# A change to a kernel

A Trainium2 kernel in raw Bass for eight cores. Each change is traced through the code before it is run; then its result is given, and at the end why.

## The inputs

From the reference program:

~~~python
D_MODEL = 1024
BATCH = 1
SEQ = 1024
DEPTH = 2
DEC_BATCH = 8
DEC_SEQ = 4
PAST_LEN = 512
PAGE_SIZE = 128
N_A_LAYERS = DEPTH // 2
N_B_LAYERS = DEPTH - N_A_LAYERS
SSM_GROUP = 16
SSM_GROUPS = D_MODEL // SSM_GROUP
SSM_STATE = 64
DT_MIN = 0.001
DT_MAX = 0.1
N_HEADS = 8
HEAD_DIM = D_MODEL // (2 * N_HEADS)
V_DIM = 2 * HEAD_DIM
Q_DIM = N_HEADS * 2 * HEAD_DIM
KV_DIM = Q_DIM + N_HEADS * V_DIM
D_FF = 4 * D_MODEL
NUM_BUCKETS = 32
MAX_DISTANCE = 128
Q_BLOCK = 128
N_MOD = 6
ALPHA = (2.0 * DEPTH) ** 0.25
BETA = (8.0 * DEPTH) ** -0.25
LN_EPS = 1e-5
NEG_INF = -1e30
kernel_name = "yoco_s5_diffattn_decoder_step"
~~~

The reference program's inputs, by name, type and shape, before any split over the cores:

~~~text
x_prompt: float32 [1, 1024, 1024]
x_sample: float32 [8, 4, 1024]
state_ssm_re: float32 [1, 8, 64, 64]
state_ssm_im: float32 [1, 8, 64, 64]
cache_k: float32 [40, 128, 8, 2, 64]
cache_v: float32 [40, 128, 8, 128]
page_table: int32 [8, 4]
c_prompt: float32 [1, 1024]
c_sample: float32 [8, 1024]
rel_bias: float32 [32, 8]
w_ada: float32 [2, 1024, 6144]
b_ada: float32 [2, 6144]
ln_g: float32 [2, 2, 1024]
ln_b: float32 [2, 2, 1024]
ssm_lam_re: float32 [1, 64, 64]
ssm_lam_im: float32 [1, 64, 64]
ssm_log_dt: float32 [1, 64]
ssm_b_re: float32 [1, 64, 64, 16]
ssm_b_im: float32 [1, 64, 64, 16]
ssm_c_re: float32 [1, 64, 16, 64]
ssm_c_im: float32 [1, 64, 16, 64]
ssm_d: float32 [1, 1024]
ssm_w_glu_a: float32 [1, 1024, 1024]
ssm_w_glu_b: float32 [1, 1024, 1024]
w_ada_kv: float32 [1024, 2048]
b_ada_kv: float32 [2048]
w_kv: float32 [1024, 2048]
attn_w_q: float32 [1, 1024, 1024]
attn_lam: float32 [1, 4, 64]
attn_subln_g: float32 [1, 128]
attn_w_o: float32 [1, 1024, 1024]
mlp_w1: float32 [2, 1024, 4096]
mlp_w2: float32 [2, 4096, 1024]
~~~

## The kernel

This version passes the check below. Parts that the changes do not touch are left out, as marked.

~~~python
import math
from contextlib import ExitStack, contextmanager
import numpy as np
import concourse.bass as bass
from concourse import mybir
F32 = mybir.dt.float32
F32R = mybir.dt.float32r
I32 = mybir.dt.int32
ALU = mybir.AluOpType
ACT = mybir.ActivationFunctionType
P = 128
D = 1024
KT = D // P
SEQ = 1024
NCORES = 8
NB, ST = 1, 4
NS = 8
NT = SEQ + NS
OWN = SEQ // NCORES
OT = OWN + NS
NCH = 3
CH = NT // NCH
LASTP = SEQ - 2 * CH
NC2 = 1 + NB
G, GC, NP = 64, 16, 64
GB = P // GC
L = 8
NCK = SEQ // L
H, HD, VD = 8, 64, 128
DFF = 4096
# ... lines 31 to 37 stand in the diff
LAM_INIT = 0.8 - 0.6 * math.exp(-0.3)
NMOD = 14
WC = 256
# ... lines 41 to 47 left out
NPT = EIS + 1
# ... lines 49 to 55 left out
    def turn(self, i, per_turn, before=0):
# ... lines 57 to 92 left out
def params_block(nc, a, m):
    MAG = 12582912.0
    with ExitStack() as c:
        sb = lambda n, s, d=F32: c.enter_context(nc.sbuf_tensor(n, s, d, side="right"))
# ... lines 97 to 101 left out
        rows = sb("prows", [G, NPT, P])
# ... lines 103 to 113 left out
        S = lambda n: signal(n)
# ... lines 115 to 119 left out
        turned, turned_out, silu_half, dve_chain, relx_set = S("p_turned"), S("p_turned_out"), S("p_silu"), S("p_dve"), S("p_relx")
# ... lines 121 to 136 left out
        for half, (x, y) in enumerate((("ssm_c_re", "ssm_c_im"), ("ssm_c_im", "ssm_c_re"))):
# ... lines 138 to 141 left out
        for half, (x, y) in enumerate((("state_ssm_re", "state_ssm_im"), ("state_ssm_im", "state_ssm_re"))):
# ... lines 143 to 147 left out
        def _(sp):
# ... lines 149 to 166 left out
        def _(pool):
# ... lines 168 to 177 left out
            wide = lambda j: m.modt[:, j * KT:(j + 1) * KT, 1:NC2].to_broadcast([P, KT, ST])
# ... lines 179 to 185 left out
        def _(act):
# ... lines 187 to 199 left out
            for t in range(2 * KT):
                act.activation(m.modt[:, t, :], m.ps[:, 7, t * NC2:(t + 1) * NC2], ACT.Identity,
                               bias=m.bat[:, t:t + 1]).then_inc(mod_added, 1)
# ... lines 203 to 405 left out
    layer, first = divmod(2 * D + n * WC, 6 * D)
    w = a["w_ada"][layer] if layer < 2 else a["w_ada_kv"]
    return w.rearrange("(k p) n -> p k n", p=P)[:, :, first:first + WC]
def ssm_block(nc, a, m):
    with ExitStack() as c:
        sb = lambda n, s, d=F32: c.enter_context(nc.sbuf_tensor(n, s, d, side="right"))
        signal = c.enter_context(semaphores(nc))
        S = lambda n: signal(n)
# ... lines 414 to 430 left out
        before = sb("before", [P, GB, NCK + 1])
# ... lines 432 to 557 left out
        def _(pe):
            pe.sem_inc(g_turned, 1)
            pe.sem_inc(y_done, 1)
            bank = lambda b, g: m.ps[:, b + g // 4, (g % 4) * P:(g % 4 + 1) * P]
# ... lines 562 to 629 left out
        def _(v):
# ... lines 631 to 653 left out
            def turn(i, s, last):
# ... lines 655 to 662 left out
                banks = lambda b: m.ps[:, b:b + 2, :].rearrange("p u (g c) -> p (u g) c", c=NCK)
# ... lines 664 to 708 left out
class Stream:
    def __init__(self, nc, c, name):
        sb = lambda n, d=F32: c.enter_context(nc.sbuf_tensor(f"{name}_{n}", [P, 2, KT * WC], d))
        self.raw, self.hi, self.lo = sb("wraw"), sb("whi", F32R), sb("wlo", F32R)
# ... lines 713 to 735 stand in the diff
        return tuple(x[:, n % 2].rearrange("p (k n) -> p k n", k=k) for x in (self.hi, self.lo))
def three_pass(pe, out, lhs, rhs, first, last):
# ... lines 738 to 740 left out
def chunk(n):
    return slice(n * CH, (n + 1) * CH)
def gated_add(v, ch, m, src, gate, tile, n, free, tmp):
# ... lines 744 to 749 left out
    v.scalar_tensor_tensor(xt[:, n * CH:n * CH + w], src[:, 0:w], gp, xt[:, n * CH:n * CH + w],
                           ALU.mult, ALU.add).then_inc(free, 1)
# ... lines 752 to 755 left out
class Norm:
# ... lines 757 to 761 left out
    def work(self, m, i):
# ... lines 763 to 775 left out
    def variance(self, pe, m, i):
# ... lines 777 to 779 left out
        work = self.work(m, i)
# ... lines 781 to 797 left out
    def modulate(self, act, m, i):
        act.wait_ge(self.scaled, i + 1)
        width = LASTP if i == NCH - 1 else CH
        work = self.work(m, i)
        for k in range(KT):
            q = act.activation(work[:, k, 0:width], m.x[:, k, i * CH:i * CH + width], ACT.Identity,
                               scale=m.cs[:, self.n, k, 0:1], bias=m.cb[:, self.n, k, 0:1])
        q.then_inc(self.h_ready, 1)
        act.wait_ge(self.h_ready, i + 1)
        if i == NCH - 1:
            act.wait_ge(self.samples_ready, 1)
        act.copy(m.hhi[:, :, chunk(i)], work).then_inc(self.hi_ready, 1)
# ... lines 810 to 821 left out
def modulations(v, ch, m):
    tt, ts = v.tensor_tensor, v.tensor_scalar
# ... lines 824 to 830 left out
def coefficients(v, ch, m):
    tt, ts = v.tensor_tensor, v.tensor_scalar
# ... lines 833 to 840 left out
    ts(m.lna[:, 0:24], m.lnt[:, 0:24], ALPHA, None, ALU.mult)
    ts(m.lna[:, 32:56], m.lnt[:, 32:56], ALPHA, None, ALU.mult)
# ... lines 843 to 849 stand in the diff
    ch(q)
# ... lines 851 to 861 stand in the diff
        S = lambda n: signal("f_" + n)
        tmp = c.enter_context(nc.sbuf_tensor("f_tmp", [P, NS], F32, side="right"))
        sig, prod = m.pair[:, 0:2], m.pair[:, 2:4]
        relu, sq = m.pair[:, 0:2], m.pair[:, 2:4]
        pair_done, sig_ready, pair_out, x_done, glu_sums = S("pair"), S("sig"), S("pair_out"), S("x_done"), S("glu_sums")
        up_done, down_done, relu_ready, bank_free, hid_hi, hid_lo, mlp_sums, gained = (
# ... lines 868 to 874 stand in the diff
        LATE = (NMOD - 2) * KT
        xrows = m.kt[:].rearrange("p h t -> p (h t)")[:, 0:SEQ // P * D].rearrange("p (t f) -> p t f", f=D)
        tiles = [(m.xsum[0:ST, 0:D], a["x_sample"].rearrange("b t f -> (b t) f"), SEQ, ST)]
# ... lines 878 to 887 left out
        HK, TURNS, UP, DOWN = 4, DFF // (4 * P), 4 * NCH, KT * NCH
# ... lines 889 to 894 left out
        KV0 = W1 + 4 * TURNS
        khi, klo = m.kk[:, 0], m.kk[:, 1]
# ... lines 897 to 908 stand in the diff
        def pieces(n):
            if n < W1:
                return glu_halves(a, st, n)
            if n < KV0:
                e, j = divmod(n - W1, 4)
                if j < 2:
                    parts, src = KT, w1[:, :, e * HK * P + j * WC:e * HK * P + (j + 1) * WC]
# ... lines 916 to 923 stand in the diff
            st.load(sp, 0, pieces(0))
            for t, (dst, src, _, _) in enumerate(tiles):
                sp.dma_start(dst, src).then_inc(row_in[t], 16)
                if t == 3:
# ... lines 928 to 946 stand in the diff
            def add_up(order, g, x_in, count, summed):
                t, n = order[g]
                pool.wait_ge(x_in, count)
                if t == 0:
                    pool.tensor_copy(m.xsum[:, chunk(n)], m.x[:, 0, chunk(n)]).then_inc(summed, 1)
                else:
                    pool.wait_ge(summed, order.index((t - 1, n)) + 1)
                    pool.tensor_tensor(m.xsum[:, chunk(n)], m.xsum[:, chunk(n)], m.x[:, t, chunk(n)], ALU.add).then_inc(summed, 1)
# ... lines 955 to 960 left out
            def hidden_low(e, first, last):
                for g in range(first, last):
                    f, n = ups[e][g]
                    pool.wait_ge(hid_hi, e * UP + g + 1)
                    pool.tensor_tensor(klo[:, f, chunk(n)], sq[:, g % 2], khi[:, f, chunk(n)].bitcast(F32),
                                       ALU.subtract).then_inc(hid_lo, 1)
# ... lines 967 to 979 left out
            for e in range(TURNS):
                if e > 0:
                    st.cut_lo(pool, W1 + 4 * e + 1)
                half = up_end(e, 0)
# ... lines 984 to 986 left out
                st.cut_lo(pool, W1 + 4 * e + 3)
                if e < LAST:
                    st.cut_lo(pool, W1 + 4 * e + 4)
# ... lines 990 to 997 stand in the diff
                act.wait_ge(pair_done, p + 1)
                if p >= 2:
                    act.wait_ge(pair_out, p - 1)
                act.activation(sig[:, p % 2], m.ps[:, 2 * (p % 3) + 1, 0:CH], ACT.Sigmoid).then_inc(sig_ready, 1)
            def squares(e, first, last):
                for g in range(first, last):
                    f, n = ups[e][g]
                    act.wait_ge(up_done, e * UP + g + 1)
                    act.activation(relu[:, g % 2], m.ps[:, g % 6, 0:CH], ACT.Relu).then_inc(relu_ready, 1)
                    act.wait_ge(bank_free, e * TURN + g + 1)
                    act.copy(khi[:, f, chunk(n)], sq[:, g % 2]).then_inc(hid_hi, 1)
            def keep_rows(first, last):
                for t in range(first, last):
                    _, _, start, n = tiles[t]
# ... lines 1012 to 1038 left out
            for e in range(TURNS):
                if e > 0:
                    st.cut_hi(act, W1 + 4 * e + 1, down_done, e * DOWN)
                half = up_end(e, 0)
# ... lines 1043 to 1054 left out
            st.cut_hi(act, KV0 + 1, down_done, TURNS * DOWN)
            norm1.modulate(act, m, 1)
# ... lines 1057 to 1066 stand in the diff
            def gate(p):
                t, n = pairs[p]
                v.wait_ge(sig_ready, p + 1)
                v.tensor_tensor(prod[:, p % 2], m.ps[:, 2 * (p % 3), 0:CH], sig[:, p % 2], ALU.mult).then_inc(pair_out, 1)
                v.wait_ge(pair_out, p + 1)
                gated_add(v, ch, m, prod[:, p % 2], 2, t, n, x_done, tmp[:])
            def hidden(e, first, last):
                for g in range(first, last):
                    v.wait_ge(relu_ready, e * UP + g + 1)
                    if e * UP + g >= 2:
                        v.wait_ge(hid_lo, e * UP + g - 1)
                    v.scalar_tensor_tensor(sq[:, g % 2], m.ps[:, g % 6, 0:CH], 0.0, relu[:, g % 2], ALU.max,
                                           ALU.mult).then_inc(bank_free, 1)
            def add(e, first, last):
                for g in range(first, last):
                    t, n = downs[e][g]
                    v.wait_ge(down_done, e * DOWN + g + 1)
                    gated_add(v, ch, m, m.ps[:, g % 6, 0:CH], 5, t, n, bank_free, tmp[:])
# ... lines 1085 to 1107 stand in the diff
            v.wait_ge(m.stored, 64)
            modulations(v, ch, m)
            v.sem_inc(mods_read, 1)
# ... lines 1111 to 1156 left out
            norm1.low_dve(v, m, 2)
            ch(v.tensor_copy(m.xo[:], m.x[:, :, NT - OT:NT]))
# ... lines 1159 to 1172 stand in the diff
            def glu_half(p, j):
                t, n = pairs[p]
# ... lines 1175 to 1179 left out
                hi, lo = halves(st.hi[:, t % 2]), halves(st.lo[:, t % 2])
# ... lines 1181 to 1188 left out
            def bank(e, g):
# ... lines 1190 to 1206 left out
            def down(e, first, last):
                for g in range(first, last):
# ... lines 1209 to 1212 left out
                    for k in range(HK):
                        if t == 0:
                            pe.wait_ge(hid_lo, e * UP + ups[e].index((k, n)) + 1)
# ... lines 1216 to 1218 left out
            def turn_keys(n, first):
                for h in range(H):
                    q = pe.transpose(m.ps[0:n, 6 + h // 4, (h % 4) * P:(h % 4 + 1) * P], m.kt[:, h, first:first + n], m.ident[:])
                q.then_inc(turned, 1)
# ... lines 1223 to 1239 stand in the diff
                        x = (m.hhi, m.hlo)
                        ends = k == 0, k == KT - 1
                        if what == "k":
                            q = three_pass(pe, m.ps[:, g % 6, 0:CH], [y[:, k, cols_] for y in w], [y[:, k, chunk(ck)] for y in x], *ends)
# ... lines 1244 to 1251 stand in the diff
                pe.wait_ge(row_in[t], 16)
                if t >= BEFORE - 1:
# ... lines 1254 to 1301 left out
            project(0, 1)
            norm1.mean(pe, m, 2, mlp_sums, 3 * KT)
# ... lines 1304 to 1311 stand in the diff
        signal = c.enter_context(semaphores(nc))
        S = lambda n: signal("t_" + n)
        KB = SEQ // P
# ... lines 1315 to 1328 left out
        bd, bias = sb("bd", [P, 2, SEQ]), sb("bias", [P, 2, SEQ])
        lg = [[sb(f"lg{s}{k}", [P, SEQ]) for k in range(2)] for s in range(2)]
        wt = sb("wt", [P, 2, KB, P])
        mx, nmx, sums, rec = sb("mx", [P, 2, 2]), sb("nmx", [P, 2, 2]), sb("sums", [P, 2, 2]), sb("rec", [P, 2, 2])
# ... lines 1333 to 1341 left out
        chain = S("dve")
        blk = c.enter_context(nc.Block())
        ck = a["cache_k"].rearrange("n p h c d -> (n p) (h c d)")
# ... lines 1345 to 1354 left out
        def _(sp):
# ... lines 1356 to 1371 left out
        def _(pool):
# ... lines 1373 to 1382 left out
        def _(act):
# ... lines 1384 to 1413 left out
        def _(pe):
# ... lines 1415 to 1435 left out
            flat = qbd[:].rearrange("p h x -> p (h x)")
# ... lines 1437 to 1500 left out
        def _(v):
            ch = Chain(v, chain)
            tt, ts, stt = v.tensor_tensor, v.tensor_scalar, v.scalar_tensor_tensor
# ... lines 1504 to 1519 left out
            for half in range(2):
                part = slice(half * HD, (half + 1) * HD)
# ... lines 1522 to 1526 left out
            def half_bias(h, u):
                s, half = h % 2, slice(u * 512, (u + 1) * 512)
# ... lines 1529 to 1550 left out
            for h in range(H):
# ... lines 1552 to 1564 left out
                if h == S_AT:
# ... lines 1566 to 1571 left out
                    ts(smax[:, 2:3], smax[:, 1:2], -1.0, None, ALU.mult).then_inc(s_soft, 1)
                if h == S_AT + 1:
                    v.wait_ge(s_exp, 1)
                    ch(v.reciprocal(ssum[:, 1:2], ssum[:, 0:1]))
                    ts(ls[:], ls[:], ssum[:, 1:2], rowlam[:, 0:1], ALU.mult, ALU.mult).then_inc(s_norm, 1)
# ... lines 1577 to 1581 left out
            v.tensor_copy(m.o[:, :, OWN:OWN + ST], m.ps[:, 6, 0:HS].rearrange("p (h t) -> p h t", t=ST)).then_inc(pv_out, 1)
            v.wait_ge(pv_out, 1)
def layer_block(nc, a, m):
    with ExitStack() as c:
# ... lines 1586 to 1604 stand in the diff
        slots = [(wo[:, :, n * WC:(n + 1) * WC], KT) for n in range(D // WC)]
        slots += [(w1[:, :, n * WC:(n + 1) * WC], KT) for n in range(DFF // WC)]
# ... lines 1607 to 1645 stand in the diff
            sp.dma_start(a["o_y_sample"].rearrange("b t f -> (b t) f"), srows[:]).then_inc(m.stored, 16)
# ... lines 1647 to 1681 stand in the diff
            tt, ts, stt = v.tensor_tensor, v.tensor_scalar, v.scalar_tensor_tensor
            ch(ts(gain[:], m.lnt[:, 64:65], 1.0 - LAM_INIT, None, ALU.mult))
            ch(v.tensor_copy(from_head[:], m.ident[0:H, 0:H].rearrange("h (j o) -> h j o", o=1).to_broadcast([H, H, P])))
            v.wait_ge(deviated, 1)
            v.reciprocal(hstd[:], hstd[:]).then_inc(inverse, 1)
            v.wait_ge(spread, 1)
# ... lines 1688 to 1760 stand in the diff
            v.tensor_copy(srows[:], m.ps[0:ST, 4:6, :].rearrange("p u q -> p (u q)")).then_inc(copied, 1)
        @blk.tensor
        def _(pe):
# ... lines 1764 to 1819 stand in the diff
                q = pe.transpose(m.ps[0:ST, 4 + k // 4, (k % 4) * P:(k % 4 + 1) * P], m.xo[:, k, OWN:OWN + ST], m.ident[:])
            q.then_inc(turned, 1)
class Mem:
    pass
def program(nc, a):
    with ExitStack() as c:
        sb = lambda n, s, d=F32: c.enter_context(nc.sbuf_tensor(n, s, d))
        m = Mem()
        m.stored = c.enter_context(nc.semaphore("outputs_stored"))
        m.ps = c.enter_context(nc.psum_tensor("ps", [P, 8, 512], F32))
        m.ident, m.ones = sb("ident", [P, P]), sb("ones", [P, P])
        m.eps = sb("eps", [P, 1])
        m.comb, m.valid = sb("comb", [2 * H * ST, H * ST]), sb("valid", [P, NCK])
        m.modt, m.bat = sb("modt", [P, NMOD * KT, NC2]), sb("bat", [P, NMOD * KT])
        m.lnt, m.lna = sb("lnt", [P, 65]), sb("lna", [P, 64])
        m.cs, m.cb = sb("cs", [P, 4, KT, NC2]), sb("cb", [P, 4, KT, NC2])
        with ExitStack() as held, ExitStack() as keys:
            with ExitStack() as ch:
                with ExitStack() as c1:
# ... lines 1839 to 1847 left out
                    with nc.sbuf_tensor("arows", [NC2, 2, D], F32, side="right") as m.arows:
                        with nc.sbuf_tensor("wada", [P, 2 * NSL, KT, WC], F32, side="right") as m.wada:
                            params_block(nc, a, m)
                    m.hhi, m.hlo = (ch.enter_context(nc.sbuf_tensor(n, [P, KT, NT], F32R)) for n in ("hhi", "hlo"))
# ... lines 1852 to 1858 stand in the diff
                m.x = xv[:, 0:KT * NT].rearrange("p (k t) -> p k t", t=NT)
                m.xsum = xv[:, KT * NT:(KT + 1) * NT]
                m.v = xv[:, 0:(SEQ // P + 1) * D].rearrange("p (t f) -> p t f", f=D)
                m.kk = sbh(keys, "kk", [P, 2, H // 2, NT], F32R)
                m.kt = nc.alloc_sbuf_tensor_at("kt", [P, H, NT], F32, offset=nc.sbuf_top)
# ... lines 1864 to 1867 left out
            m.wo0 = held.enter_context(nc.sbuf_tensor("wo0", [P, KT * WC], F32))
# ... lines 1869 to 1890 left out
    own.update(c_valid=valid, c_keymask=keymask)
    return {name + "_in": np.ascontiguousarray(x) for name, x in own.items()}
def kernel(**inputs):
# ... lines 1894 to 1910 left out
    for name, _ in _OUTS:
        parts = [x["out_" + name] for x in r]
# ... lines 1913 to 1917 left out
~~~

## The check

Each version is built for the chip and then run in the instruction-level simulator with its race detector on. The run must end, and the outputs must be finite and agree with the reference within bounds. A version can fail by a data race, a semaphore race, a deadlock, NaN or inf, wrong values, a read of memory that it has not written, or a refusal by the build. The simulator fills memory that was never written with NaN and refuses most reads of bytes that still belong to an earlier tile.

## Change 1, to the kernel above

~~~diff
--- before.py
+++ after.py
@@ -31,7 +31,8 @@
 PAGE = 128
 PAST = 512
 NPG = PAST // PAGE
-RING, CUTS = 6, 4
+RING = 12
+TW = OWN + ST
 ALPHA = (2.0 * 2) ** 0.25
 LN_EPS = 1e-5
 NEG = -1e30
@@ -713,23 +714,27 @@
         signal = c.enter_context(semaphores(nc))
         self.landed = [signal(f"{name}_landed0"), signal(f"{name}_landed1")]
         self.hi_ready, self.lo_ready = signal(f"{name}_hi_ready"), signal(f"{name}_lo_ready")
-    def load(self, sp, n, pieces):
+    def load(self, sp, n, pieces, free=None, count=None):
         if n >= 2:
-            sp.wait_ge(self.lo_ready, n - 1)
+            sp.wait_ge(free or self.lo_ready, count or n - 1)
         for dst, src in pieces:
             sp.dma_start(dst, src).then_inc(self.landed[n % 2], 16)
     def landed_by(self, n):
         glu = min(n, KT - 2 + n % 2)
         return 32 * (glu // 2 + 1) + 16 * (n // 2 - glu // 2)
-    def cut_hi(self, act, n, done=None, count=None):
-        act.wait_ge(self.landed[n % 2], self.landed_by(n))
+    def cut_hi(self, act, n, done=None, count=None, slot=None):
+        slot = n if slot is None else slot
+        act.wait_ge(self.landed[slot % 2], self.landed_by(slot))
         if done is not None:
             act.wait_ge(done, count)
-        act.copy(self.hi[:, n % 2], self.raw[:, n % 2]).then_inc(self.hi_ready, 1)
-    def cut_lo(self, pool, n):
+        act.copy(self.hi[:, n % 2], self.raw[:, slot % 2]).then_inc(self.hi_ready, 1)
+    def cut_lo(self, pool, n, slot=None):
+        slot = n if slot is None else slot
         pool.wait_ge(self.hi_ready, n + 1)
-        pool.tensor_tensor(self.lo[:, n % 2], self.raw[:, n % 2], self.hi[:, n % 2].bitcast(F32),
+        pool.tensor_tensor(self.lo[:, n % 2], self.raw[:, slot % 2], self.hi[:, n % 2].bitcast(F32),
                            ALU.subtract).then_inc(self.lo_ready, 1)
+    def wait_landed(self, pe, slot):
+        pe.wait_ge(self.landed[slot % 2], self.landed_by(slot))
     def wait_cut(self, pe, n):
         pe.wait_ge(self.lo_ready, n + 1)
     def parts(self, n, k):
@@ -843,7 +848,7 @@
     v.tensor_copy(m.lna[:, 24:32], m.lnt[:, 24:32])
     ch(v.tensor_copy(m.lna[:, 56:64], m.lnt[:, 56:64]))
 def modulate(v, ch, m, dst, n, tiles=slice(0, KT)):
-    parts = ((0, slice(0, OWN)), (1, slice(OWN, OT)))
+    parts = ((0, slice(0, OWN)), (1, slice(OWN, TW)))
     wide = lambda x, b, w: x[:, n, tiles, b:b + 1].to_broadcast([P, tiles.stop - tiles.start, w])
     for b, cols in parts:
         q = v.tensor_tensor(dst[:, tiles, cols], m.xo[:, tiles, cols], wide(m.cs, b, cols.stop - cols.start), ALU.mult)
@@ -851,11 +856,6 @@
     for b, cols in parts:
         q = v.tensor_tensor(dst[:, tiles, cols], dst[:, tiles, cols], wide(m.cb, b, cols.stop - cols.start), ALU.add)
     return q
-def two_pass(pe, out, w, x, first, last):
-    pe.matmul(out, w[0], x, start=first, stop=False)
-    return pe.matmul(out, w[1], x, start=False, stop=last)
-def both(m, bank, banks=1):
-    return [m.ps[:, bank:bank + banks, h * OT:(h + 1) * OT] for h in range(2)]
 def first_layer_block(nc, a, m, st):
     with ExitStack() as c:
         signal = c.enter_context(semaphores(nc))
@@ -868,7 +868,7 @@
             S("up"), S("down"), S("relu"), S("free"), S("hid_hi"), S("hid_lo"), S("mlp_sums"), S("gained"))
         done, kv_free, half_added, values_in = S("done"), S("kv_free"), S("half"), S("values_in")
         turned, copied = S("turned"), S("copied")
-        modulated, rounded, own_cut, chain = S("modulated"), S("rounded"), S("own_cut"), S("dve")
+        modulated, chain = S("modulated"), S("dve")
         norm0, norm1 = Norm(S, "n0", 0, 3), Norm(S, "n1", 1, 0)
         rows_turned, rows_copied, pads, arows_in, arows_turned, mods_read = (
             S("rows_turned"), S("rows_copied"), S("pads"), S("arows_in"), S("arows_turned"), S("mods_read"))
@@ -897,12 +897,15 @@
         up_end = lambda e, half: max(g for g, (f, _) in enumerate(ups[e]) if f // 2 == half) + 1
         last_a = max(g for g, (t, _) in enumerate(downs[-1]) if t < KT // 2) + 1
         TT, KS, QS, TPS = SEQ // P + 1, D // WC, D // WC, WC // P
-        SLOTS = 2 * KS + QS
+        order = [("k", s) for s in range(KS)] + [(what, s) for s in range(KS) for what in ("q", "v")]
+        SLOTS = len(order)
+        place = {x: n for n, x in enumerate(order)}
+        cut_of = {n: KV0 + sum(what != "q" for what, _ in order[:n]) for n, (what, _) in enumerate(order) if what != "q"}
         groups = [(n, "k", t, ck) for ck in range(NCH) for n in range(2) for t in range(TPS)]
-        groups += [(n, "k", t, ck) for n in range(2, KS) for ck in range(NCH) for t in range(TPS)]
-        groups += [(n, "v", t, 0) for n in range(KS, 2 * KS) for t in range(TT)]
-        groups += [(n, "q", t, 0) for n in range(2 * KS, SLOTS) for t in range(TPS)]
+        groups += [(n, what, t, ck) for n, (what, _) in enumerate(order) if n >= 2
+                   for ck in range(NCH if what == "k" else 1) for t in range(TT if what == "v" else TPS)]
         end = [max(g for g, x in enumerate(groups) if x[0] == n) + 1 for n in range(SLOTS)]
+        first_q = groups.index((place["q", 0], "q", 0, 0))
         rows = m.v[:, TT - 1, :]
         cols = lambda w: w.rearrange("(k p) n -> p k n", p=P)
         w1, w2, wk, wq = cols(a["mlp_w1"][0]), cols(a["mlp_w2"][0]), cols(a["w_kv"]), cols(a["attn_w_q"][0])
@@ -916,8 +919,9 @@
                 else:
                     parts, src = HK, w2[:, e * HK:(e + 1) * HK, (j - 2) * 512:(j - 1) * 512]
             else:
-                w, s = (wk, n - KV0) if n < KV0 + 2 * KS else (wq, n - KV0 - 2 * KS)
-                parts, src = KT, w[:, :, s * WC:(s + 1) * WC]
+                what, s = order[n - KV0]
+                s += KS * (what == "v")
+                parts, src = KT, (wq if what == "q" else wk)[:, :, s * WC:(s + 1) * WC]
             return [(st.raw[:, n % 2].rearrange("p (k n) -> p k n", k=parts), src)]
         @blk.sync
         def _(sp):
@@ -928,19 +932,30 @@
                     for b in range(NC2):
                         sp.dma_start(arows[:, b, :], a["s_mod"][b].rearrange("(r f) -> r f", f=P)).then_inc(arows_in, 16)
                     st.load(sp, 1, pieces(1))
-            for n in range(2, KV0 + 2 * KS + 2):
+            def load_projection(n):
+                before = n - 2
+                if before < 0:
+                    st.load(sp, KV0 + n, pieces(KV0 + n))
+                elif order[before][0] == "q":
+                    st.load(sp, KV0 + n, pieces(KV0 + n), done, end[before])
+                else:
+                    st.load(sp, KV0 + n, pieces(KV0 + n), st.lo_ready, cut_of[before] + 1)
+            for n in range(2, KV0):
                 st.load(sp, n, pieces(n))
-            sp.wait_ge(kv_free, end[2 * KS - 1])
-            row = P - NS
-            sp.dma_start(a["o_v_sample"].rearrange("b t h e -> (b t) (h e)"), m.v[row:row + ST, TT - 1, :]).then_inc(m.stored, 16)
-            sp.dma_start(m.vn, m.v[row:row + ST, TT - 1, :]).then_inc(values_in, 16)
-            sp.dma_start(a["o_v_prompt"][0].rearrange("p h e -> p (h e)"), m.v[:, TT - 2, :]).then_inc(m.stored, 16)
-            for n in range(KV0 + 2 * KS + 2, KV0 + SLOTS):
-                st.load(sp, n, pieces(n))
+            for n in range(place["v", 0] + 2):
+                load_projection(n)
             sp.wait_ge(copied, 1)
             sp.dma_start(a["o_k_prompt"][0].rearrange("p h c d -> p (h c d)"), rows).then_inc(m.stored, 16)
             sp.wait_ge(copied, 2)
-            sp.dma_start(a["o_k_sample"].rearrange("b t h c d -> (b t) (h c d)"), rows[0:ST]).then_inc(m.stored, 16)
+            sp.dma_start(a["o_k_sample"].rearrange("b t h c d -> (b t) (h c d)"), m.tail[32:32 + ST]).then_inc(m.stored, 16)
+            for n in range(place["v", 0] + 2, SLOTS):
+                load_projection(n)
+            sp.wait_ge(kv_free, end[SLOTS - 1])
+            row = P - NS
+            sp.dma_start(m.vn, m.v[row:row + ST, TT - 1, :]).then_inc(values_in, 16)
+            sp.dma_start(a["o_v_sample"].rearrange("b t h e -> (b t) (h e)"), m.v[row:row + ST, TT - 1, :]).then_inc(m.stored, 16)
+            sp.dma_start(a["o_v_prompt"][0].rearrange("p h e -> p (h e)"), m.v[:, TT - 2, :]).then_inc(m.stored, 16)
+            sp.wait_ge(values_in, 16)
             sp.wait_ge(m.stored, 64 + 32 + 32)
         @blk.gpsimd
         def _(pool):
@@ -990,8 +1005,9 @@
             add_mlp(0, last_a)
             st.cut_lo(pool, KV0)
             add_mlp(last_a, DOWN)
-            for n in range(KV0 + 1, KV0 + SLOTS):
-                st.cut_lo(pool, n)
+            for n in range(1, SLOTS):
+                if n in cut_of:
+                    st.cut_lo(pool, cut_of[n], KV0 + n)
         @blk.scalar
         def _(act):
             def sigmoid(p):
@@ -1057,10 +1073,10 @@
             norm1.square(act, m, 2)
             norm1.deviation(act, m, 2)
             norm1.modulate(act, m, 2)
-            act.wait_ge(modulated, 1)
-            act.copy(m.oh[:, :, 0, :], m.q).then_inc(rounded, 1)
+            held_by = {cut_of[n]: end[n] for n in cut_of}
             for n in range(2, SLOTS):
-                st.cut_hi(act, KV0 + n, done, end[n - 2])
+                if n in cut_of:
+                    st.cut_hi(act, cut_of[n], done, held_by[cut_of[n] - 2], KV0 + n)
         @blk.vector
         def _(v):
             ch = Chain(v, chain)
@@ -1085,23 +1101,21 @@
             def keep(first, last):
                 for g in range(first, last):
                     n, what, t, ck = groups[g]
-                    if what == "q" and n == 2 * KS and t == 0:
-                        v.wait_ge(own_cut, 1)
+                    s = order[n][1]
+                    if g == first_q:
                         v.wait_ge(turned, 1)
-                        v.wait_ge(values_in, 16)
-                        v.wait_ge(m.stored, 64 + 32)
                         v.tensor_copy(rows, m.ps[:, 6:8, :].rearrange("p u q -> p (u q)")).then_inc(copied, 1)
+                        v.wait_ge(turned, 2)
+                        v.tensor_copy(m.tail[32:32 + ST], m.ps[0:ST, 6:8, :].rearrange("p u q -> p (u q)")).then_inc(copied, 1)
                     v.wait_ge(done, g + 1)
                     if what == "k":
-                        q = v.tensor_copy(m.kt[:, n * TPS + t, chunk(ck)], m.ps[:, g % 6, 0:CH])
+                        q = v.tensor_copy(m.kt[:, s * TPS + t, chunk(ck)], m.ps[:, g % 6, 0:CH])
                     elif what == "v":
-                        q = v.tensor_copy(m.v[:, t, (n - KS) * WC:(n - KS + 1) * WC], m.ps[:, g % 6, 0:WC])
+                        if s == 0 and t == TT - 1:
+                            v.wait_ge(m.stored, 64 + 32)
+                        q = v.tensor_copy(m.v[:, t, s * WC:(s + 1) * WC], m.ps[:, g % 6, 0:WC])
                     else:
-                        h = (n - 2 * KS) * TPS + t
-                        x, y = both(m, g % 6)
-                        v.tensor_copy(m.q[:, h, :], x[:, 0]).then_inc(half_added, 1)
-                        v.wait_ge(half_added, h + 1)
-                        q = v.tensor_tensor(m.q[:, h, :], m.q[:, h, :], y[:, 0], ALU.add)
+                        q = v.tensor_copy(m.q[:, s * TPS + t, 0:TW], m.ps[:, g % 6, 0:TW])
                     q.then_inc(kv_free, 1)
             st.cut_lo(v, 0)
             v.wait_ge(arows_turned, 1)
@@ -1159,14 +1173,8 @@
             coef = lambda o: m.lna[:, o + KT:o + 2 * KT].rearrange("p (k o) -> p k o", o=1).to_broadcast([P, KT, OT])
             ch(v.tensor_tensor(m.xo[:], m.xo[:], coef(0), ALU.mult))
             ch(v.tensor_tensor(m.xo[:], m.xo[:], coef(32), ALU.add))
-            modulate(v, ch, m, m.q, 3).then_inc(modulated, 1)
-            keep(4, 12)
-            v.wait_ge(rounded, 1)
-            v.tensor_tensor(m.oh[:, :, 1, :], m.q, m.oh[:, :, 0, :].bitcast(F32), ALU.subtract).then_inc(own_cut, 1)
-            keep(12, len(groups))
-            v.wait_ge(turned, 2)
-            v.wait_ge(m.stored, 64 + 48)
-            v.tensor_copy(rows[0:ST], m.ps[0:ST, 6:8, :].rearrange("p u q -> p (u q)")).then_inc(copied, 1)
+            modulate(v, ch, m, m.oh, 3).then_inc(modulated, 1)
+            keep(4, len(groups))
         @blk.tensor
         def _(pe):
             halves = lambda x: [x[:, h * KT * P:(h + 1) * KT * P].rearrange("p (k n) -> p k n", n=P) for h in range(2)]
@@ -1223,17 +1231,24 @@
             def project(first, last):
                 for g in range(first, last):
                     n, what, t, ck = groups[g]
-                    if what == "q" and n == 2 * KS and t == 0:
-                        pe.wait_ge(own_cut, 1)
+                    if g == first_q:
+                        pe.wait_ge(kv_free, end[KS - 1])
                         turn_keys(P, SEQ - P)
-                    st.wait_cut(pe, KV0 + n)
+                        pe.wait_ge(copied, 1)
+                        turn_keys(ST, SEQ)
+                        pe.wait_ge(modulated, 1)
+                    if what == "q":
+                        st.wait_landed(pe, KV0 + n)
+                        w = st.raw[:, (KV0 + n) % 2].rearrange("p (k n) -> p k n", k=KT)
+                    else:
+                        st.wait_cut(pe, cut_of[n])
+                        w = st.parts(cut_of[n], KT)
                     if what == "k" and n == 0 and t == 0:
                         norm1.wait_input(pe, ck)
                     if g >= 6:
                         pe.wait_ge(kv_free, g - 5)
                     else:
                         pe.wait_ge(bank_free, TURNS * TURN + g - 5)
-                    w = st.parts(KV0 + n, KT)
                     start = t * P if t < TT - 1 else NT - P
                     cols_ = slice(t * P, (t + 1) * P)
                     for k in range(KT):
@@ -1244,8 +1259,7 @@
                         elif what == "v":
                             q = three_pass(pe, m.ps[:, g % 6, 0:WC], [y[:, k, start:start + P] for y in x], [y[:, k, :] for y in w], *ends)
                         else:
-                            q = two_pass(pe, m.ps[:, g % 6, 0:2 * OT], [y[:, k, cols_] for y in w],
-                                         m.oh[:, k].rearrange("p c t -> p (c t)"), *ends)
+                            q = pe.matmul(m.ps[:, g % 6, 0:TW], w[:, k, cols_], m.oh[:, k, 0:TW], start=ends[0], stop=ends[1])
                     q.then_inc(done, 1)
             def turn_row(t):
                 src, _, _, n = tiles[t]
@@ -1304,8 +1318,6 @@
             project(1, 4)
             norm1.variance(pe, m, 2)
             project(4, len(groups))
-            pe.wait_ge(copied, 1)
-            turn_keys(ST, SEQ)
 def attention_block(nc, a, m):
     with ExitStack() as c:
         sb = lambda n, s, d=F32: c.enter_context(nc.sbuf_tensor("t_" + n, s, d, side="right"))
@@ -1586,19 +1598,18 @@
         sb = lambda n, s, d=F32: c.enter_context(nc.sbuf_tensor("e_" + n, s, d, side="right"))
         signal = c.enter_context(semaphores(nc))
         S = lambda n: signal("e_" + n)
-        raw, whi, wlo = sb("raw", [P, RING, KT * WC]), sb("whi", [P, CUTS, KT * WC], F32R), sb("wlo", [P, CUTS, KT * WC], F32R)
+        raw = sb("raw", [P, RING, KT * WC])
         FT = DFF // P
-        hid, sq, part = sb("hid", [P, FT, 2, OT], F32R), sb("sq", [P, 2, 2, OT]), sb("part", [P, 2, WC // P, OT])
-        work, std, gain = sb("work", [P, KT, OT]), sb("std", [P, 2, OT]), sb("gain", [P, 1])
+        TPS = WC // P
+        hid, relu = sb("hid", [P, FT, TW]), sb("relu", [P, 2, TPS, TW])
+        work, sums, std, gain = sb("work", [P, KT, TW]), sb("sums", [P, KT, TW]), sb("std", [P, 2, TW]), sb("gain", [P, 1])
         rows, srows = sb("rows", [P, D]), sb("srows", [ST, D])
         landed = [S(f"landed{i}") for i in range(RING)]
-        hi_cut, lo_cut, used = S("hi_cut"), [S("lo_cut0"), S("lo_cut1")], S("used")
-        squared, summed, deviated, ready, rounded, oh_ready = (
-            S("squared"), S("summed"), S("deviated"), S("ready"), S("rounded"), S("oh"))
-        added, sq_ready, hid_hi, hid_lo, chain = S("added"), S("sq_r"), S("hid_hi"), S("hid_lo"), S("dve")
+        used, squared, summed, deviated, ready = S("used"), S("squared"), S("summed"), S("deviated"), S("ready")
+        added, relu_ready, hid_ready, y_ready, chain = S("added"), S("relu"), S("hid"), S("y"), S("dve")
         half_done, turned, copied, heads_set, inverse, spread = (
             S("half_done"), S("turned"), S("copied"), S("heads_set"), S("inverse"), S("spread"))
-        to_head, from_head, hstd = sb("to_head", [P, H, H]), sb("from_head", [H, H, P]), sb("hstd", [H, OT])
+        to_head, from_head, hstd = sb("to_head", [P, H, H]), sb("from_head", [H, H, P]), sb("hstd", [H, TW])
         blk = c.enter_context(nc.Block())
         cols = lambda w: w.rearrange("(k p) n -> p k n", p=P)
         wo, w1, w2 = cols(a["attn_w_o"][0]), cols(a["mlp_w1"][1]), cols(a["mlp_w2"][1])
@@ -1607,39 +1618,22 @@
         KPS = KT * WC // D
         slots += [(w2[:, n * KPS:(n + 1) * KPS, :], KPS) for n in range(FT // KPS)]
         NWO, NUP = D // WC, DFF // WC
-        TPS = WC // P
-        AHEAD = CUTS - 1
-        flat = lambda x: x.rearrange("p c t -> p (c t)")
         HALVES = (slice(0, KT // 2), slice(KT // 2, KT))
-        def cut_hi(act, n):
-            if n >= len(slots):
-                return
-            if n >= 1:
-                act.wait_ge(landed[n % RING], 16 * (n // RING + (n % RING > 0)))
-            if n >= CUTS:
-                act.wait_ge(used, n - CUTS + 1)
-            act.copy(whi[:, n % CUTS], m.wo0[:] if n == 0 else raw[:, n % RING]).then_inc(hi_cut, 1)
-        def cut_lo(engine, n, parity):
-            if n >= len(slots) or n % 2 != parity:
-                return
-            engine.wait_ge(hi_cut, n + 1)
-            engine.tensor_tensor(wlo[:, n % CUTS], m.wo0[:] if n == 0 else raw[:, n % RING], whi[:, n % CUTS].bitcast(F32),
-                                 ALU.subtract).then_inc(lo_cut[parity], 1)
+        xo = m.xo[:, :, 0:TW]
         @blk.gpsimd
         def _(pool):
             pool.memset(to_head[:], 0.0).then_inc(heads_set, 1)
             pool.wait_ge(heads_set, 1)
             pool.memset(to_head[:].rearrange("p h j -> p (h j)")[:, 0:H * H:H + 1], 1.0 / VD).then_inc(heads_set, 1)
-            for n in range(len(slots)):
-                cut_lo(pool, n, 0)
         @blk.sync
         def _(sp):
             for n, (src, k) in enumerate(slots):
                 if n == 0:
                     continue
-                if n >= RING:
-                    sp.wait_ge(lo_cut[n % 2], (n - RING) // 2 + 1)
-                sp.dma_start(raw[:, n % RING].rearrange("p (k n) -> p k n", k=k), src).then_inc(landed[n % RING], 16)
+                i = n - 1
+                if i >= RING:
+                    sp.wait_ge(used, n - RING + 1)
+                sp.dma_start(raw[:, i % RING].rearrange("p (k n) -> p k n", k=k), src).then_inc(landed[i % RING], 16)
             sp.wait_ge(copied, 1)
             sp.dma_start(a["o_y_prompt"][0], rows[:]).then_inc(m.stored, 16)
             sp.wait_ge(copied, 2)
@@ -1647,35 +1641,23 @@
             sp.wait_ge(m.stored, 64 + 32 + 32 + 32)
         @blk.scalar
         def _(act):
-            act.activation(work[:], m.o[:], ACT.Square).then_inc(squared, 1)
-            cut_hi(act, 0)
+            act.activation(work[:], m.o[:, :, 0:TW], ACT.Square).then_inc(squared, 1)
             act.wait_ge(summed, 1)
-            act.activation(hstd[:], m.ps[0:H, 0, 0:OT], ACT.Sqrt, bias=m.eps[0:H]).then_inc(deviated, 1)
-            act.wait_ge(ready, 1)
-            act.copy(m.oh[:, :, 0, :], work[:]).then_inc(rounded, 1)
-            for n in range(1, AHEAD):
-                cut_hi(act, n)
-            for n in range(NWO):
-                cut_hi(act, n + AHEAD)
-            def norm(i, last):
-                act.wait_ge(ready, 3 * i - 1)
+            act.activation(hstd[:], m.ps[0:H, 0, 0:TW], ACT.Sqrt, bias=m.eps[0:H]).then_inc(deviated, 1)
+            def norm(i):
+                act.wait_ge(ready, 2 if i == 1 else 5)
                 for tiles in HALVES:
-                    act.activation(work[:, tiles], m.xo[:, tiles], ACT.Square).then_inc(squared, 1)
+                    act.activation(work[:, tiles], xo[:, tiles], ACT.Square).then_inc(squared, 1)
                 act.wait_ge(summed, 2 * i + 1)
-                act.activation(std[:, 0, :], m.ps[:, 1, 0:OT], ACT.Sqrt, bias=m.eps[:]).then_inc(deviated, 1)
-                if not last:
-                    for half, tiles in enumerate(HALVES):
-                        act.wait_ge(ready, 3 * i + half)
-                        act.copy(m.oh[:, tiles, 0, :], work[:, tiles]).then_inc(rounded, 1)
-            norm(1, False)
-            for n in range(NUP + 1):
-                cut_hi(act, NWO + n + AHEAD)
-                if n >= 1:
-                    act.wait_ge(sq_ready, n)
-                    act.copy(hid[:, (n - 1) * TPS:n * TPS, 0, :], sq[:, (n - 1) % 2]).then_inc(hid_hi, 1)
-            for n in range(NWO + NUP + 1 + AHEAD, len(slots)):
-                cut_hi(act, n)
-            norm(2, True)
+                act.activation(std[:, 0, :], m.ps[:, 1, 0:TW], ACT.Sqrt, bias=m.eps[:]).then_inc(deviated, 1)
+            norm(1)
+            for n in range(NUP):
+                act.wait_ge(used, NWO + n + 1)
+                if n >= 2:
+                    act.wait_ge(hid_ready, n - 1)
+                b = (n * TPS) % 8
+                act.activation(relu[:, n % 2], m.ps[:, b:b + TPS, 0:TW], ACT.Relu).then_inc(relu_ready, 1)
+            norm(2)
         @blk.vector
         def _(v):
             ch = Chain(v, chain)
@@ -1688,73 +1670,47 @@
             for j in range(3):
                 n = min(3, H - 3 * j)
                 heads = slice(3 * j, 3 * j + n)
-                q = stt(work[:, heads], m.o[:, heads], gain[:, 0:1], m.ps[:, 1 + j, 0:n * OT].rearrange("p (h t) -> p h t", t=OT),
-                        ALU.mult, ALU.mult)
+                q = stt(m.oh[:, heads, 0:TW], m.o[:, heads, 0:TW], gain[:, 0:1],
+                        m.ps[:, 1 + j, 0:n * TW].rearrange("p (h t) -> p h t", t=TW), ALU.mult, ALU.mult)
             q.then_inc(ready, 1)
-            v.wait_ge(rounded, 1)
-            tt(m.oh[:, :, 1, :], work[:], m.oh[:, :, 0, :].bitcast(F32), ALU.subtract).then_inc(oh_ready, 1)
-            for n in range(1, AHEAD):
-                cut_lo(v, n, 1)
             def gated(t, n, gate):
-                lo, hi = both(m, t, n)
-                sums = work[:, t:t + n, :]
                 g = lambda b, w: m.modt[:, gate * KT + t:gate * KT + t + n, b:b + 1].to_broadcast([P, n, w])
-                parts = ((0, slice(0, OWN)), (1, slice(OWN, OT)))
-                ch(v.tensor_copy(sums, lo))
-                ch(tt(sums, sums, hi, ALU.add))
-                for b, c_ in parts:
-                    q = tt(sums[:, :, c_], sums[:, :, c_], g(b, c_.stop - c_.start), ALU.mult)
+                for b, c_ in ((0, slice(0, OWN)), (1, slice(OWN, TW))):
+                    q = tt(sums[:, t:t + n, c_], m.ps[:, t:t + n, c_], g(b, c_.stop - c_.start), ALU.mult)
                 ch(q)
-                return tt(m.xo[:, t:t + n, :], m.xo[:, t:t + n, :], sums, ALU.add)
+                return tt(xo[:, t:t + n, :], xo[:, t:t + n, :], sums[:, t:t + n, :], ALU.add)
             for n in range(NWO):
-                cut_lo(v, n + AHEAD, 1)
                 v.wait_ge(used, n + 1)
                 gated(n * TPS, TPS, 8).then_inc(added, 1)
-            wide = lambda x: x.rearrange("p (o t) -> p o t", o=1).to_broadcast([P, KT, OT])
+            wide = lambda x: x.rearrange("p (o t) -> p o t", o=1).to_broadcast([P, KT, TW])
             def norm(i, n, last):
                 v.wait_ge(summed, 2 * i)
-                tt(m.xo[:], m.xo[:], wide(m.ps[:, 0, 0:OT]), ALU.subtract).then_inc(ready, 1)
+                tt(xo, xo, wide(m.ps[:, 0, 0:TW]), ALU.subtract).then_inc(ready, 1)
                 v.wait_ge(deviated, i + 1)
                 ch(v.reciprocal(std[:, 1, :], std[:, 0, :]))
                 for tiles in HALVES:
-                    ch(tt(m.xo[:, tiles], m.xo[:, tiles], wide(std[:, 1, :])[:, tiles], ALU.mult))
+                    ch(tt(xo[:, tiles], xo[:, tiles], wide(std[:, 1, :])[:, tiles], ALU.mult))
                     if not last:
-                        modulate(v, ch, m, work, n, tiles).then_inc(ready, 1)
+                        modulate(v, ch, m, m.oh, n, tiles).then_inc(ready, 1)
+                for k in range(KT):
+                    q = ts(xo[:, k, :], xo[:, k, :], m.lna[:, n * KT + k:n * KT + k + 1],
+                           m.lna[:, 32 + n * KT + k:32 + n * KT + k + 1], ALU.mult, ALU.add)
+                    if last and k % (KT // 2) == KT // 2 - 1:
+                        q.then_inc(y_ready, 1)
                 if not last:
-                    for half, tiles in enumerate(HALVES):
-                        v.wait_ge(rounded, 2 * i + half)
-                        tt(m.oh[:, tiles, 1, :], work[:, tiles], m.oh[:, tiles, 0, :].bitcast(F32), ALU.subtract).then_inc(oh_ready, 1)
-                for k in range(KT):
-                    q = ts(m.xo[:, k, :], m.xo[:, k, :], m.lna[:, n * KT + k:n * KT + k + 1],
-                           m.lna[:, 32 + n * KT + k:32 + n * KT + k + 1], ALU.mult, ALU.add)
-                    if last and k == KT // 2 - 1:
-                        q.then_inc(oh_ready, 1)
-                ch(q)
+                    ch(q)
             v.wait_ge(added, NWO)
             norm(1, 2, False)
-            def hidden_low(n):
-                v.wait_ge(hid_hi, n + 1)
-                tt(hid[:, n * TPS:(n + 1) * TPS, 1, :], sq[:, n % 2], hid[:, n * TPS:(n + 1) * TPS, 0, :].bitcast(F32),
-                   ALU.subtract).then_inc(hid_lo, 1)
             for n in range(NUP):
-                cut_lo(v, NWO + n + AHEAD, 1)
-                v.wait_ge(used, NWO + n + 1)
-                lo, hi = both(m, (n * TPS) % 8, TPS)
-                both_added = part[:, n % 2]
-                ch(v.tensor_copy(both_added, lo))
-                ch(tt(both_added, both_added, hi, ALU.add))
-                stt(sq[:, n % 2], both_added, 0.0, both_added, ALU.max, ALU.mult).then_inc(sq_ready, 1)
-                if n >= 1:
-                    hidden_low(n - 1)
-            hidden_low(NUP - 1)
-            for n in range(NWO + NUP + AHEAD, len(slots)):
-                cut_lo(v, n, 1)
+                v.wait_ge(relu_ready, n + 1)
+                b = (n * TPS) % 8
+                stt(hid[:, n * TPS:(n + 1) * TPS, :], m.ps[:, b:b + TPS, 0:TW], 0.0, relu[:, n % 2], ALU.max, ALU.mult
+                    ).then_inc(hid_ready, 1)
             for t, sem, count in ((0, half_done, 1), (KT // 2, used, len(slots))):
                 v.wait_ge(sem, count)
                 gated(t, KT // 2, 11).then_inc(added, 1)
             v.wait_ge(added, NWO + 2)
             norm(2, 3, True)
-            v.sem_inc(oh_ready, 1)
             v.wait_ge(turned, 1)
             v.tensor_copy(rows[:], m.ps[:, 2:4, :].rearrange("p u q -> p (u q)")).then_inc(copied, 1)
             v.wait_ge(turned, 2)
@@ -1764,56 +1720,57 @@
             pe.wait_ge(heads_set, 2)
             pe.wait_ge(squared, 1)
             for h in range(H):
-                q = pe.matmul(m.ps[0:H, 0, 0:OT], to_head[:, h, :], work[:, h, :], start=(h == 0), stop=(h == H - 1))
+                q = pe.matmul(m.ps[0:H, 0, 0:TW], to_head[:, h, :], work[:, h, :], start=(h == 0), stop=(h == H - 1))
             q.then_inc(summed, 1)
             pe.wait_ge(inverse, 1)
             for h in range(H):
-                q = pe.matmul(m.ps[:, 1 + h // 3, (h % 3) * OT:(h % 3 + 1) * OT], from_head[:, h, :], hstd[:], start=True, stop=True)
+                q = pe.matmul(m.ps[:, 1 + h // 3, (h % 3) * TW:(h % 3 + 1) * TW], from_head[:, h, :], hstd[:], start=True, stop=True)
             q.then_inc(spread, 1)
             def weights(n, k):
-                pe.wait_ge(lo_cut[n % 2], n // 2 + 1)
-                return [x[:, n % CUTS].rearrange("p (k n) -> p k n", k=k) for x in (whi, wlo)]
-            def columns(n, bank, x):
+                if n == 0:
+                    return m.wo0[:].rearrange("p (k n) -> p k n", k=k)
+                i = n - 1
+                pe.wait_ge(landed[i % RING], 16 * (i // RING + 1))
+                return raw[:, i % RING].rearrange("p (k n) -> p k n", k=k)
+            def columns(n, bank):
                 w = weights(n, KT)
                 for j in range(TPS):
                     for k in range(KT):
                         if n == NWO and j == 0:
-                            pe.wait_ge(oh_ready, 2 + k // (KT // 2))
-                        q = two_pass(pe, m.ps[:, bank + j, 0:2 * OT], [y[:, k, j * P:(j + 1) * P] for y in w],
-                                     flat(x[:, k]), k == 0, k == KT - 1)
+                            pe.wait_ge(ready, 3 + k // (KT // 2))
+                        q = pe.matmul(m.ps[:, bank + j, 0:TW], w[:, k, j * P:(j + 1) * P], m.oh[:, k, 0:TW],
+                                      start=(k == 0), stop=(k == KT - 1))
                 q.then_inc(used, 1)
             def norm(i):
                 for k in range(KT):
                     pe.wait_ge(added, k // TPS + 1 if i == 1 else NWO + 1 + k // (KT // 2))
-                    q = pe.matmul(m.ps[:, 0, 0:OT], m.ones[:], m.xo[:, k, :], start=(k == 0), stop=(k == KT - 1))
+                    q = pe.matmul(m.ps[:, 0, 0:TW], m.ones[:], xo[:, k, :], start=(k == 0), stop=(k == KT - 1))
                 q.then_inc(summed, 1)
                 for k in range(KT):
                     pe.wait_ge(squared, 2 * i + k // (KT // 2))
-                    q = pe.matmul(m.ps[:, 1, 0:OT], m.ones[:], work[:, k, :], start=(k == 0), stop=(k == KT - 1))
+                    q = pe.matmul(m.ps[:, 1, 0:TW], m.ones[:], work[:, k, :], start=(k == 0), stop=(k == KT - 1))
                 q.then_inc(summed, 1)
-            pe.wait_ge(oh_ready, 1)
+            pe.wait_ge(ready, 1)
             for n in range(NWO):
-                columns(n, n * TPS, m.oh)
+                columns(n, n * TPS)
             norm(1)
             for n in range(NUP):
                 if n >= 4:
-                    pe.wait_ge(sq_ready, n - 3)
-                columns(NWO + n, (n * TPS) % 8, m.oh)
-            pe.wait_ge(sq_ready, NUP)
+                    pe.wait_ge(hid_ready, n - 3)
+                columns(NWO + n, (n * TPS) % 8)
+            pe.wait_ge(hid_ready, NUP)
             for n in range(FT // KPS):
                 w = weights(NWO + NUP + n, KPS)
-                pe.wait_ge(hid_lo, n * KPS // TPS + 1)
                 for t in range(KT):
                     for k in range(KPS):
                         f = n * KPS + k
-                        q = two_pass(pe, m.ps[:, t, 0:2 * OT], [y[:, k, t * P:(t + 1) * P] for y in w],
-                                     flat(hid[:, f]), f == 0, f == FT - 1)
+                        q = pe.matmul(m.ps[:, t, 0:TW], w[:, k, t * P:(t + 1) * P], hid[:, f, :], start=(f == 0), stop=(f == FT - 1))
                     if n == FT // KPS - 1 and t == KT // 2 - 1:
                         q.then_inc(half_done, 1)
                 q.then_inc(used, 1)
             norm(2)
             for k in range(KT):
-                pe.wait_ge(oh_ready, 4 + k // (KT // 2))
+                pe.wait_ge(y_ready, 1 + k // (KT // 2))
                 q = pe.transpose(m.ps[:, 2 + k // 4, (k % 4) * P:(k % 4 + 1) * P], m.xo[:, k, 0:OWN], m.ident[:])
             q.then_inc(turned, 1)
             for k in range(KT):
@@ -1852,7 +1809,7 @@
                     ssm_block(nc, a, m)
                 st = Stream(nc, ch, "first")
                 sbh = lambda stack, n, s, d=F32: stack.enter_context(nc.sbuf_tensor(n, s, d, side="right"))
-                m.xo, m.oh = sbh(held, "xo", [P, KT, OT]), sbh(held, "oh", [P, KT, 2, OT], F32R)
+                m.xo, m.oh = sbh(held, "xo", [P, KT, OT]), sbh(held, "oh", [P, KT, OT])
                 m.pair = sbh(held, "pair", [P, 4, CH])
                 m.q = m.pair[:].rearrange("p n t -> p (n t)")[:, 0:H * OT].rearrange("p (h t) -> p h t", t=OT)
                 xv = sbh(keys, "xv", [P, (KT + 1) * NT])
~~~

### Trace

1. Hunks in order.
 - Constants: `RING = 12`, `TW = OWN + ST` = 132; `CUTS` goes.
 - `Stream`: `load` takes a `free` semaphore and count; `cut_hi`/`cut_lo` separate the cut index (hi/lo buffers) from the load slot (raw, `landed`); `wait_landed` is new.
 - `modulate`: second part becomes 128:132. `two_pass` and `both` go.
 - First block: `order` interleaves q and v; new `place`, `cut_of`, `groups`, `first_q`. SP loads and stores are reordered, with the key sample row stored from `m.tail[32:36]`. Pool and ACT cuts skip q. `keep` copies the turned keys before q. `modulate` writes `m.oh`. PE q uses uncut `raw` with `m.oh`.
 - `layer_block`: no cuts; a ring of 12 raw slots; new `relu`, `sums`; semaphores `ready`, `relu_ready`, `hid_ready`, `y_ready`.
 - `m.oh` becomes `[P, KT, OT]` F32.

2. Projection numbering. KS = QS = 4, so `order` is k0..k3, then q0 v0 q1 v1 q2 v2 q3 v3, SLOTS = 12. `place["v",0]` = 5. `cut_of`: n=0..3 → KV0+0..3, n=5→+4, 7→+5, 9→+6, 11→+7. Cut indices stay consecutive, so `hi_ready` and `lo_ready` counts of index+1 hold. ACT makes the cuts in that order, pool likewise from `range(1, SLOTS)`.

3. Is a raw half overwritten while still in use? Loads 2 to 5 wait `lo_ready` KV0+1..KV0+4, the low cuts of k0..k3, which follow their high cuts. Load 6 has q0 before it and waits `done, end[4]`, the last matmul reading that raw half. Load 7 waits `lo_ready` KV0+5 (v0 cut). Load 10 waits `end[8]`; load 11 waits KV0+7 (v2 at n=9). Every reuse follows its reader. Only one load is in flight per `landed` semaphore, so the full-count requirement for DMA semaphores in the Trainium skill's "DMA: Bandwidth & Descriptors" is met; `landed_by` is given the slot, not the cut.

4. Cut buffer reuse: `held_by[cut_of[n] - 2]`. k2 waits end[0], k3 end[1], v0 (cut +4) end[2], v1 (cut +5) end[3], v2 end[5], v3 end[7]. Each is the last group reading that hi/lo half. PE takes `st.parts(cut_of[n], KT)` after `wait_cut`, the same index.

5. Groups: 12 for k0/k1, 6 each for k2 and k3, so `first_q` = 24; then q 2, v 9, alternating, total 68. Bank g%6 is protected by `kv_free, g - 5`, whose increments come once per group in `keep`. For q the copy is now one instruction and still carries one increment. Head `s * TPS + t` runs 0..7; the v weight slice uses `s + KS`, columns 1024 to 2047.

6. Could the key turning deadlock? PE at g=24 waits `kv_free` = 24; DVE has kept groups 0..23 before it waits `turned` 1. PE transposes into banks 6 and 7 → `turned` 1 → DVE copies rows → `copied` 1 → PE transposes the samples → `turned` 2 → DVE copies → `copied` 2 → DVE waits `done` 25. PE meanwhile waits `modulated` 1, incremented by DVE before `keep(4, ...)`. SP sits at load 6 on `done, end[4]`; load 4 and load 5 were issued before that, so q0 can run. SP then passes `copied` 1 and 2 and issues both stores. No circle forms.

7. `rows` is `m.v[:, 8, :]`. Its first V write is v0, t=8, behind `v.wait_ge(m.stored, 64 + 32)`. The 96 is made of the earlier 64 and the two key stores; the V stores come only after `kv_free, end[11]`, so they cannot supply that count. SP reaches the key stores once q0 is done, without needing v0. The later t=8 writes (s=1..3) follow the same wait on DVE. Are the underlying `m.x`/`xsum` bytes dead at g=24? Chunk-2 keys have been projected from `hhi`, so the normalization reads are behind, and `m.xo` was copied earlier on DVE.

8. `m.tail[32:32 + ST]` takes 4 by 1024 floats; partition start 32 is a quadrant boundary. The definition of `m.tail` and its other readers are in left-out lines, so extent and later use cannot be confirmed from here. Its own write and store are ordered by `copied` 2.

9. `m.q` aliases `m.pair`. DVE now writes it only at q groups, later than the old `modulate`; the pair traffic of the MLP is finished by then. Columns 132..135 keep old finite bytes. Whether attention reads them is in left-out lines; the sample output there is `OWN:OWN + ST`.
 `m.oh` 0:132 is written by `modulate` before PE reads `m.oh[:, k, 0:TW]`. Weights and moving operand are both F32, no F32R mix remains, and 132 columns fit a bank.

10. End of SP: `values_in` 16 and `stored` 128 = 64+32+32. The removed `values_in` wait on DVE protected rows shared with V; V now comes last, and the SP wait keeps the `m.vn` copy inside the block.

11. Layer space, bytes per partition: raw grows 49152→98304, but whi/wlo (65536) vanish; hid 34816→16896, relu 2112, sums 4224, and oh halves. The total falls.

12. Ring: slot n uses i=n-1. n=1..12 go in freely; n=13 waits `used` 2, meaning slots 0 and 1 are done, and slot 1 owned raw[0]. Last n=35 waits 24, so slot 23 is done, the owner of raw[10]. PE waits `landed[i % 12]` 16*(i//12+1): slot 13 → 32. Slot 0 reads `m.wo0`, which the old code also read in this block without a landed wait; the load is in unseen lines.

13. `ready` counts: head norm 1; norm(1) subtract 2, halves 3, 4; norm(2) subtract 5. ACT waits 2 and 5; PE waits 1, then 3 + k//4. `squared`: 1, 2, 3, 4, 5 against 2i + k//4. `summed` 1..5 against 2i and 2i+1. `deviated` 1..3 against i+1. All agree. Spread output: 3*132 = 396 columns of a bank, each with its own start and no accumulation open, so cleared bits lose nothing.

14. PSUM in the layer. wo groups use banks 2n, 2n+1; DVE reads after `used`. PE norm(1) overwrites bank 0 only after `added` 1, and bank 1 after `squared` 2, which follows all adds. Is a bank shared by ACT and DVE in the up phase? ACT's Relu finishes (`relu_ready`) before DVE reads those banks; ACT's next read is two banks on. PE at n=4 waits `hid_ready` 1. Relu buffer n%2 at n=2 waits `hid_ready` 1. Each DVE up instruction has one PSUM tensor input, the other being `relu` in SBUF. Bank 1's sqrt read precedes `ready` 3.

15. Down phase starts at `hid_ready` 16. `half_done` covers banks 0..3 while PE writes 4..7. PE norm(2) waits `added` 5, then 6, matching NWO+1 and NWO+2. `sums` belongs to DVE alone; `work` passes between ACT and PE only. `m.oh` rewriting in norm(1) follows all wo matmuls through `summed` 2.

16. Output: the last norm increments `y_ready` after k=3 and k=7; PE waits 1 + k//4, and prompt and sample transposes follow. The removed `ch(q)` in the last pass is covered since DVE reads no `xo` afterwards. After norm(1) the `ch(q)` remains. The multiplication into `sums` is split over disjoint columns and followed by `ch(q)` before the add; VectorE is strict FIFO, so the last one finishing covers the first.

17. Weighing: no printed line yields a failure. The riskiest new access is the V overwrite of `rows` at t=8, closed by `v.wait_ge(m.stored, 64 + 32)`; the residual doubt is the unseen extent and use of `m.tail`, and unseen uses of `m.oh`. Removing rounded operands in favour of F32 can only bring values closer to the reference. The forecast is a pass.

Verdict before the run: it passes the check (chance of passing: 77 in 100).

### Result

The version passed the check. It also gave the right result on a Trainium2 chip.

## Why change 1 passed

A near version failed with a data race:

~~~text
RaceCondition: Single-core race (core 0)
WRITE(xo) without proper synchronization with prior op READ(xo) which is Activation instruction #597, but this WRITE is only synchronized with Activation instructions through #596.
Prior Instruction I-15385 : ACT Activation wait:S[e_ready]>=1 out=[dt.float32@e_work_set:[[1056, 128], [1, 528]]] in=[dt.float32@xo_set:[[1088, 128], [136, 4], [1, 132]], 0, 1, 0] func=ActivationFunctionType.Square  update:S[e_squared]++1
[cut]
~~~

From that version to this one:

~~~diff
--- before.py
+++ after.py
@@ -1646,5 +1646,5 @@
             act.activation(hstd[:], m.ps[0:H, 0, 0:TW], ACT.Sqrt, bias=m.eps[0:H]).then_inc(deviated, 1)
             def norm(i):
-                act.wait_ge(ready, 2 * i - 1 if i == 1 else 4)
+                act.wait_ge(ready, 2 if i == 1 else 5)
                 for tiles in HALVES:
                     act.activation(work[:, tiles], xo[:, tiles], ACT.Square).then_inc(squared, 1)
~~~

The easiest place to break is the count on `ready`, which in `layer_block` now also does the work of the removed `oh_ready`, apart from the final output signal, which moved to `y_ready`. By the code, DVE raises it to 1 after the head norm, 2 after `tt(xo, xo, wide(m.ps[:, 0, 0:TW]), ALU.subtract)`, 3 and 4 after the two `modulate` halves, and 5 after the second norm's subtraction. ACT's squares must follow the subtraction, so `act.wait_ge(ready, 2 if i == 1 else 5)` names exactly those two counts. DVE's next write to `xo`, the multiply by `std`, waits `deviated`, which ACT raises only after its squares. So that line puts ACT's read after the subtraction, and DVE's wait on `deviated` puts the next write after the read.

The near version evaluated `2 * i - 1` to 1 for i = 1, the head norm's count. The message shows this: ACT's Square waits `S[e_ready]>=1` while reading `xo`, and a WRITE of `xo` is synchronized only through Activation #596, not #597. The writing instruction is not named; likely it is the mean subtraction or one of the `gated` adds before it. Its 4 for i = 2 is one short in the same way, which the message does not reach (not run). The Trainium skill's overview, "Trainium Architecture — The Big Picture", says that engines run in parallel and synchronize only through semaphores; a wait for a count that an earlier increment already supplies does not order the later write, and that missing order is the message's complaint.

This version passed the simulator and separately gave the right result on the chip.

The trace in hindsight. The forecast was right. Step 13 decided it: it lists `ready` as 1, 2, 3, 4, 5 and matches ACT's waits 2 and 5 to the two subtractions, and it matches `deviated` to i+1, which holds DVE's next write of `xo`. Recounted: 68 groups, load 11 on KV0+7, last ring load n=35 on `used` 24, `squared` 2 to 5. Steps 8, 9 and 12 leaned on left-out lines for `m.tail`, the spare columns of `m.q` and the load of `m.wo0`; the pass and the chip run show no fault there. Step 17's "can only bring values closer" was a guess; the result shows only that the values are close enough.

To carry over. When a change merges several signals into one semaphore, list every increment in program order and check that each wait's number names the write its reader needs, for every trip of the loop.
